# A change to a kernel

A Trainium2 kernel in raw Bass. Each change is traced through the code before it is run; then its result is given, and at the end why.

## The inputs

From the reference program:

~~~python
D_MODEL = 1024
BATCH = 1
SEQ = 256
DEPTH = 1
DIFF_HEADS = D_MODEL // 256
DIFF_QK_DIM = 64
DIFF_V_DIM = 2 * DIFF_QK_DIM
DIFF_WIDTH = DIFF_HEADS * DIFF_V_DIM
MOBA_HEADS = D_MODEL // 128
MOBA_HEAD_DIM = 64
MOBA_WIDTH = MOBA_HEADS * MOBA_HEAD_DIM
MOBA_BLOCK = 256
MOBA_TOPK = 3
MIX_WIDTH = DIFF_WIDTH + MOBA_WIDTH
Q_BLOCK = 128
DIFF_QK_COLS = DIFF_HEADS * 2 * DIFF_QK_DIM
IN_COLS = 2 * DIFF_QK_COLS + DIFF_WIDTH + 3 * MOBA_WIDTH
REL_BUCKETS = 32
REL_MAX_DIST = 128
N_BIAS_COLS = 2 * DIFF_HEADS + MOBA_HEADS
PEER_HEADS = 8
PEER_NKEYS = 128
PEER_N_EXPERTS = PEER_NKEYS * PEER_NKEYS
PEER_KEY_DIM = 128
PEER_TOPK = 16
PEER_CHUNK = 128
NORM_EPS = 1e-6
NEG_INF = -1e30
kernel_name = 'hymba_diffattn_moba_peer_block'
_drawn_inputs = setup_inputs
def setup_inputs(seed: int = 0) -> dict:
    key = jax.random.key(seed)
    ks = jax.random.split(key, 18)
    D = D_MODEL
    f32 = jnp.float32
    nrm = lambda k, shape, s: jax.random.normal(k, shape, f32) * s
    return {
        'x': nrm(ks[0], (BATCH, SEQ, D), 1.0),
        'c': nrm(ks[1], (BATCH, D), 1.0),
        'rel_bias': nrm(ks[2], (REL_BUCKETS, N_BIAS_COLS), 0.5),
        'w_ada': nrm(ks[3], (DEPTH, D, 6 * D), D ** -0.5),
        'b_ada': nrm(ks[4], (DEPTH, 6 * D), 0.02),
        'norm1_g': 1.0 + nrm(ks[5], (DEPTH, D), 0.05),
        'w_in': nrm(ks[6], (DEPTH, D, IN_COLS), D ** -0.5),
        'diff_lambda': nrm(ks[7], (DEPTH, 4, DIFF_QK_DIM), 0.1),
        'diff_subln_g': 1.0 + nrm(ks[8], (DEPTH, DIFF_V_DIM), 0.05),
        'w_out': nrm(ks[9], (DEPTH, MIX_WIDTH, D), MIX_WIDTH ** -0.5),
        'norm2_g': 1.0 + nrm(ks[10], (DEPTH, D), 0.05),
        'peer_wq': nrm(ks[11], (DEPTH, D, PEER_HEADS * 2 * PEER_KEY_DIM), D ** -0.5),
        'peer_keys': nrm(ks[12], (DEPTH, PEER_HEADS, 2, PEER_NKEYS, PEER_KEY_DIM), PEER_KEY_DIM ** -0.5),
        'peer_u': nrm(ks[13], (DEPTH, PEER_N_EXPERTS, D), D ** -0.5),
        'peer_v': nrm(ks[14], (DEPTH, PEER_N_EXPERTS, D), PEER_HEADS ** -0.5),
        'final_g': 1.0 + nrm(ks[15], (D,), 0.05),
    }
def setup_inputs(seed=0):
    import zlib
    import numpy as np
    out = dict(_drawn_inputs(seed))
    spreads = {}
    factors = {}
    for name, (base, spread) in spreads.items():
        noise = np.random.default_rng([zlib.crc32(name.encode()), seed]).standard_normal(out[name].shape)
        drawn = base * np.exp(spread * noise) if base else spread * noise
        out[name] = __import__('jax').numpy.asarray(drawn.astype(out[name].dtype))
    for name, factor in factors.items():
        out[name] = (out[name] * factor).astype(out[name].dtype)
    return out
~~~

## The kernel

This version passes the check below. Parts that the changes do not touch are left out, as marked.

~~~python
from contextlib import ExitStack
import concourse.bass as bass
from concourse import mybir
P = 128
D = 1024
SEQ = 256
DC = D // P
TT = SEQ // P
DIFF_HEADS = 4
MOBA_HEADS = 8
DH = 64
GW = 256
MAPS = 2 * DIFF_HEADS + MOBA_HEADS
PAIRS = MAPS // 2
UNITS = TT * PAIRS
REL_BUCKETS = 32
HEADS = 8
TOPK = 16
HK = HEADS * TOPK
KEYS = 128
LISTS = 2 * HEADS
BLOCKS = 128
HALF = BLOCKS // 2
RAW = 4
PARTS = 4
LATE = 12
EXP_AT = 44
TURN_AT = 56
GT = 4
GP = 2
GATE_SCALE = 2.0 ** 14
EPS = 1e-6
MASKED = -1e30
LAMBDA_INIT = 0.8 - 0.6
QK_SCALE = DH ** -0.5
TABLE = P - 1 + SEQ
LOG_BUCKETS = [16, 19, 21, 24, 27, 31, 35, 40, 46, 52, 59, 67, 77, 87, 99, 113]
PIECE = DC * D
ALU = mybir.AluOpType
ACT = mybir.ActivationFunctionType
AX = mybir.AxisListType
# ... lines 42 to 44 left out
U32 = mybir.dt.uint32
def spread(ap, dim, n):
    shape = list(ap.shape)
    shape.insert(dim, n)
    return ap.unsqueeze(dim).broadcast_to(shape)
def hybrid_peer_layer(nc, x, c_col, rel_t, w_ada, cols, b_row, lam, final_g,
                      w_in, w_out, wq, keys_t, u_t, v_b, out):
    base = (nc.sbuf_base + 31) // 32 * 32
    with ExitStack() as ctx:
        ctx.enter_context(nc.sbuf_tensor("arena", [P, 52900], F32))
        def at(name, word, shape, dt=F32):
            return nc.alloc_sbuf_tensor_at(name, shape, dt, offset=base + 4 * word)
        def sem(name):
            return ctx.enter_context(nc.semaphore(name))
        R = [0, PIECE, 2 * PIECE, 3 * PIECE, 4 * PIECE]
# ... lines 60 to 68 left out
        full = {n: at(n, w, [P, DC, D]) for n, w in place.items()}
# ... lines 70 to 80 left out
        score = at("score", R[3], [P, TT, LISTS, KEYS])
        qT = at("qT", R[3] + 4096, [P, LISTS, SEQ])
# ... lines 83 to 100 left out
        acc_g2 = at("acc_g2", RAW0, [P, D])
# ... lines 102 to 109 left out
        bias = at("bias", M0, [P, MAPS, SEQ])
        diff_out = at("diff_out", M0, [P, TT, 512])
        head_junk = at("head_junk", M0 + 1024, [P, TT * DIFF_HEADS, P])
        brow2 = at("brow2", M0, [1, D])
        keys = at("keys", M0 + 2048, [P, LISTS, KEYS])
# ... lines 115 to 128 left out
        def sm(name, shape):
            n = 1
            for s in shape[1:]:
                n *= s
            t = at(name, small[0], shape)
            small[0] += (n + 7) // 8 * 8
            return t
# ... lines 136 to 158 left out
        banks = ctx.enter_context(nc.psum_tensor("banks", [P, 8, 512], F32))
        bank = [banks[:, n, :] for n in range(8)]
        scratch = nc.dram_tensor("bias_table", [MAPS, TABLE], F32, kind="Internal")
        x_in, c_in, small_in, lam_sem, rel_in, g1row_in, g2row_in, fin_in = map(
            sem, ("x_in", "c_in", "small_in", "lam_sem", "rel_in", "g1row_in", "g2row_in", "fin_in"))
        part_in = [[sem(f"part_in{n}_{e}") for e in range(PARTS)] for n in range(2)]
        win0_in = [sem(f"win0_in{n}") for n in range(D // GW)]
        names = ("win1", "win2", "g1", "sc2", "sh2", "wo", "wq0", "g2", "wq1", "keys")
        loaded = {n: sem(f"loaded_{n}") for n in names}
        raw_full = [sem(f"raw_full{n}") for n in range(RAW)]
        table_built, table_out, bias_in, out_done = map(sem, ("table_built", "table_out", "bias_in", "out_done"))
        const_ready, ones_ready, pool_step = map(sem, ("const_ready", "ones_ready", "pool_step"))
        cact_ready, squared, rooted, diag_ready, lam_exp, lam_ready = map(
            sem, ("cact_ready", "squared", "rooted", "diag_ready", "lam_exp", "lam_ready"))
        v_step = sem("v_step")
        ada_step = sem("ada_step")
        sc1_ready, sh1_product, sh1_step, sh1_ready, mod_ready = map(
            sem, ("sc1_ready", "sh1_product", "sh1_step", "sh1_ready", "mod_ready"))
        var_ready, acc_ready, cols_ready, rows_ready, cols_read, rows_read = map(
            sem, ("var_ready", "acc_ready", "cols_ready", "rows_ready", "cols_read", "rows_read"))
        xT_ready, hT_even, hT_odd, h_high, h_split, proj_out = map(
            sem, ("xT_ready", "hT_even", "hT_odd", "h_high", "h_split", "proj_out"))
# ... lines 181 to 188 left out
        q_out, s_ready, s_out = map(sem, ("q_out", "s_ready", "s_out"))
# ... lines 190 to 196 left out
        block = ctx.enter_context(nc.Block())
        GROUPS = [(n, col) for n in ("win0", "win1", "win2", "wo", "wq0", "wq1") for col in range(0, D, GW)]
        N_IN, N_OUT = 12, 4
        WO, WQ = N_IN, N_IN + N_OUT
        GIVES = [(kind, n * (GW if kind == "v" else 2)) for n in range(4) for kind in "qkv"]
        STEPS = [(g, e, third) for g in range(N_IN) for e in range(2) for third in range(3)]
        FIRST = 21
        FILL = [5, 5, 5, 4, 5, 4, 5, 4, 5, 4, 5, 0]
        assert FIRST + sum(FILL) == len(STEPS) and len(FILL) == LATE
        def steps_at(a):
            return STEPS[FIRST + sum(FILL[:a]):FIRST + sum(FILL[:a + 1])]
        def done_at(a):
            return [g for g, e, third in steps_at(a) if (e, third) == (1, 2)]
        def early(g, a):
            return (g, 1, 2) in steps_at(a)[:3]
        def high_slot(w):
            return high_of[w % 2 if w < N_IN else 2 + w % 2]
        ADA = ["g1", "sc2", "sh2", "g2"]
        ada_w = {"g1": g1_w, "sc2": sc2_w, "sh2": sh2_w, "g2": g2_w}
        def unit(a):
            return a // 8, a // 2 % TT, a // 4 % 2 * 2 + a % 2
        def score_banks(a):
            return (3, 4) if a > LATE and a % 2 else (0, 1)
        def pT_bank(a):
            return 5 if a > LATE and a % 2 else 2
        def same_banks(a):
            return a if a <= LATE else a - 1
        def place_pairs(c):
            return c // 2, c % 2 * SEQ
        def place_h(c):
            return c // 4 * 2 + c % 2, c % 4 // 2 * SEQ
        def place_h2(c):
            return (c + 4) % 8, 0
        @block.sync
        def _(sp):
            def load(name, dst, src):
                sp.dma_start(dst[:, :, :], src).then_inc(loaded[name], 16)
            sp.dma_start(ccol[:, :], c_col).then_inc(c_in, 16)
            sp.dma_start(small_cols[:, :], cols).then_inc(small_in, 16)
            sp.dma_start(lam_in[:, :], lam.broadcast_to([P, 4 * DH])).then_inc(lam_sem, 16)
            sp.dma_start(xs[:, :, :], x.rearrange("(t p) d -> p t d", p=P)).then_inc(x_in, 16)
            for e in range(PARTS):
                c = slice(e * GW, (e + 1) * GW)
                for n, (dst, src) in ((1, (sh1_w, w_ada[0])), (0, (sc1_w, w_ada[1]))):
                    sp.dma_start(dst[:, :, c], src[:, :, c]).then_inc(part_in[n][e], 16)
            for g in range(D // GW):
                c = slice(g * GW, (g + 1) * GW)
                sp.dma_start(full["win0"][:, :, c], w_in[0][:, :, c]).then_inc(win0_in[g], 16)
            sp.wait_ge(sc1_ready, PARTS)
            load("win1", full["win1"], w_in[1])
            sp.wait_ge(table_out, 16)
            sp.dma_start(bias[:, :, :], bass.AP(tensor=scratch, offset=0, ap=[[1, P], [TABLE, MAPS], [1, SEQ]])
                         ).then_inc(bias_in, 16)
            sp.wait_ge(sh1_ready, PARTS)
            load("win2", full["win2"], w_in[2])
            sp.wait_ge(group_done, 4)
            load("g1", g1_w, w_ada[2])
            sp.wait_ge(group_done, 8)
            load("sc2", sc2_w, w_ada[4])
            sp.wait_ge(acc_ready, 1)
            load("wo", full["wo"], w_out)
            sp.wait_ge(group_done, N_IN)
            load("sh2", sh2_w, w_ada[3])
            sp.wait_ge(acc_ready, 2)
            load("wq0", full["wq0"], wq[0])
            sp.wait_ge(logits_ready, UNITS)
            load("keys", keys, keys_t)
            sp.wait_ge(nat_ready, TT)
            sp.dma_start(brow2[:, :], b_row[1:2, :]).then_inc(g2row_in, 16)
            sp.wait_ge(acc_ready, 3)
            load("wq1", full["wq1"], wq[1])
            sp.wait_ge(x1_ready, N_OUT)
            load("g2", g2_w, w_ada[5])
            sp.wait_ge(rows_ready, 3)
            sp.wait_ge(h2_split, DC // 2)
            for n in range(RAW):
# ... lines 273 to 288 left out
            for t in range(TT):
                sp.wait_ge(final_ready, t + 1)
                sp.dma_start(out[t * P:(t + 1) * P, :], xs[:, t, :]).then_inc(out_done, 16)
            sp.wait_ge(out_done, 16 * TT)
        @block.gpsimd
        def _(pool):
# ... lines 295 to 299 left out
            nc.gpsimd.affine_select(out=ident[:, :], in_=ident[:, :], compare_op=ALU.not_equal, fill=1.0,
                                    base=0, pattern=[[-1, P]], channel_multiplier=1).then_inc(const_ready, 1)
            nc.gpsimd.memset(table[:, 0:P - 1], MASKED).then_inc(table_built, 1)
            pool.wait_ge(rel_in, 16)
            half = REL_BUCKETS // 2
# ... lines 305 to 338 left out
            def low(n, s):
                pool.wait_ge(high_ready, n + 1)
                nc.gpsimd.tensor_tensor(split[:, s % 2, 1, :], raw[:, s, :],
                                        split[:, s % 2, 0, :].bitcast(F32), ALU.subtract).then_inc(low_ready, 1)
# ... lines 343 to 347 left out
        def _(sc):
# ... lines 349 to 358 left out
            nc.scalar.activation(lexp[:, :], lsum[:, :], ACT.Exp).then_inc(lam_exp, 1)
            def warm_table(n, func):
                sc.wait_ge(ones_ready, 1)
                nc.scalar.activation(warm[:, n:n + 1], ones[:, 0:1], func)
            def high_group(w):
                name, col = GROUPS[w]
                sc.wait_ge(win0_in[w] if name == "win0" else loaded[name], 16)
                if w >= 2:
                    sc.wait_ge(group_done, w - 1)
                nc.scalar.activation(high_slot(w)[:, :, :], full[name][:, :, col:col + GW], ACT.Copy
                                     ).then_inc(group_high, 1)
            def high_columns(dst, a, b, nth, place, src_ready, even, odd, done):
                c = 2 * b
                sc.wait_ge(mod_ready, nth)
                n, col = place(c)
                sc.wait_ge(src_ready, c + 1 if place is place_h2 else c // 4 * 4 + 4)
                nc.scalar.activation(hT[:, c, :], bank[n][:, col:col + SEQ], ACT.Identity, scale=a[:, 0, c:c + 1],
                                     bias=a[:, 1, c:c + 1]).then_inc(even, 1)
                sc.wait_ge(even, b + 1)
                sc.wait_ge(odd, b + 1)
                nc.scalar.activation(dst[:, 0, c:c + 2, :], hT[:, c:c + 2, :], ACT.Copy).then_inc(done, 1)
            def shift_products(e):
                sc.wait_ge(part_in[1][e], 16)
                for c in range(DC):
                    w = sh1_w[:, c, e * GW:(e + 1) * GW]
                    nc.scalar.activation(w, w, ACT.Copy, scale=cact[:, c:c + 1]).then_inc(sh1_product, 1)
            def proj_copy(g):
                sc.wait_ge(group_done, g + 1)
                kind, n = GIVES[g]
                src = bank[4 - g % 2]
                if kind == "v":
                    if g == 2:
                        sc.wait_ge(lam_ready, 2)
                        sc.wait_ge(table_out, 16)
                    nc.scalar.activation(v[:, :, n:n + GW], src.rearrange("p (t n) -> p t n", t=TT), ACT.Copy
                                         ).then_inc(proj_out, 1)
                else:
                    n += PAIRS if kind == "k" else 0
                    nc.scalar.activation(qk[:, n:n + 2, :].rearrange("p a s -> p (a s)"), src, ACT.Copy,
                                         scale=QK_SCALE if kind == "q" else 1.0).then_inc(proj_out, 1)
            def exps(a):
                nk = (unit(a)[1] + 1) * P
                sc.wait_ge(max_ready, a + 1)
                if a >= 2:
                    sc.wait_ge(pT_ready, a - 1)
                for m in range(2):
                    nc.scalar.activation(prob[:, a % 2, m, 0:nk], logit[:, a % 2, m, 0:nk], ACT.Exp,
                                         bias=nmax[:, a, m:m + 1], accum_out=psum_[:, a, m:m + 1]
                                         ).then_inc(exp_done, 1)
            def pT_copy(a):
                moba, t, _ = unit(a)
                n = (t + 1) * (1 + moba)
                sc.wait_ge(pT_ready, a + 1)
                if a >= 2:
                    sc.wait_ge(pv_done, a - 1)
                nc.scalar.activation(probT[:, a % 2, 0:n, :].rearrange("p n q -> p (n q)"),
                                     bank[pT_bank(a)][:, 0:n * P], ACT.Copy).then_inc(pT_out, 1)
# ... lines 416 to 428 left out
            for a in range(UNITS):
# ... lines 430 to 443 left out
                if a == 8:
                    sc.wait_ge(pv_done, 8)
                    nc.scalar.activation(diff_out[:, :, :], banks[:, 6:8, :], ACT.Copy).then_inc(pv_out, 1)
                if a == UNITS - 2:
                    sc.wait_ge(var_ready, 2)
                    nc.scalar.activation(hrs[:, :], hsq[:, :], ACT.Sqrt).then_inc(rooted, 1)
            sc.wait_ge(scores_ready, UNITS)
            for w in range(WO, WQ):
                high_group(w)
# ... lines 453 to 465 left out
            for g in range(LISTS // 2):
                sc.wait_ge(group_done, WQ + g + 1)
                nc.scalar.activation(qT[:, 2 * g:2 * g + 2, :].rearrange("p a s -> p (a s)"), bank[4 + g % 4],
                                     ACT.Copy).then_inc(q_out, 1)
                if WQ + g + 2 < len(GROUPS):
                    high_group(WQ + g + 2)
            warm_table(0, ACT.Gelu)
            for g in range(TT * LISTS // 4):
                t, l = g // 4, 4 * (g % 4)
                sc.wait_ge(s_ready, g + 1)
                nc.scalar.activation(score[:, t, l:l + 4, :].rearrange("p l n -> p (l n)"), bank[2 + g % 4],
                                     ACT.Copy).then_inc(s_out, 1)
            def high(n, s, i):
                sc.wait_ge(raw_full[s], i * (16 // RAW) + 16)
                if not (isinstance(n, int) and n < 2):
                    sc.wait_ge(block_used, n - 1)
                nc.scalar.activation(split[:, s % 2, 0, :], raw[:, s, :], ACT.Copy).then_inc(high_ready, 1)
            def gelu(n, s):
                sc.wait_ge(block_used, n + 1)
                nc.scalar.activation(act[:, bass.ds(n, 1), :].rearrange("p a s -> p (a s)"),
                                     bank[4 + s % 2][:, 0:SEQ], ACT.Gelu).then_inc(act_out, 1)
            def whigh(j, s):
                nc.scalar.activation(wsplit[:, s % 2, 0, :], act[:, bass.ds(j, 1), :].rearrange("p a s -> p (a s)"),
                                     ACT.Copy).then_inc(wh_ready, 1)
            def u_blocks(i):
                for s in range(RAW):
                    high(i + s, s, i)
                    if not (isinstance(i, int) and i + s == 0):
                        gelu(i + (s - 1), s - 1)
            u_blocks(0)
            with sc.Fori(1, EXP_AT // RAW) as turn:
                i = turn * RAW
                u_blocks(i)
# ... lines 499 to 534 left out
        def _(pe):
            def to_columns(src, done, chunks, place, scaled=False):
                for c in chunks:
                    for t in range(TT):
                        b, col = place(c)
                        dst, here = bank[b][:, col + t * P:col + (t + 1) * P], src[:, t, c * P:(c + 1) * P]
                        if scaled:
                            last = nc.tensor.matmul(dst, here, diag[:, t, :], start=True, stop=True)
                        else:
                            last = nc.tensor.transpose(dst, here, ident[:, :])
                    last.then_inc(done, 1)
            def first_columns(e):
                dst = bank[4 + e]
                for k, ready in enumerate((sc1_ready, sh1_ready)):
                    pe.wait_ge(ready, e + 1)
                    for n in range(2):
                        c = 2 * e + n
                        last = nc.tensor.matmul(dst[:, 2 * k + n:2 * k + n + 1], acc[:, 1 - k, c * P:(c + 1) * P],
                                                ones[:, 0:1], start=True, stop=True)
                last.then_inc(cols_ready, 1)
            def mod_column(k, col, two):
                pe.wait_ge(acc_ready, k + 1)
                for half in range(2):
                    for e in range(DC // 2):
                        c = half * DC // 2 + e
                        last = nc.tensor.matmul(bank[two[half]][:, col + e:col + e + 1],
                                                acc[:, k % 2, c * P:(c + 1) * P], ones[:, 0:1], start=True, stop=True)
                    last.then_inc(cols_ready, 1)
            def mod_row(src, brow, half, dst):
                cols = slice(half * 512, half * 512 + 512)
                nc.tensor.matmul(dst, ones[:, :], src[:, cols], start=True, stop=False)
                return nc.tensor.matmul(dst, ones[0:1, :], brow[0:1, cols], start=False, stop=True)
# ... lines 567 to 595 left out
            def group(w, x, dst, rows, x_split=None):
                for e in range(2):
                    for third in range(3):
                        group_step(w, x, dst, rows, e, third, x_split)
            def proj_step(g, e, third):
                if g >= 2 and (e, third) == (0, 0):
                    pe.wait_ge(proj_out, g - 1)
                group_step(g, hh, bank[4 - g % 2], GIVES[g][0] == "v", e, third, h_split if g == 0 else None)
            pe.wait_ge(diag_ready, TT)
# ... lines 605 to 609 left out
            def scores(a):
                moba, t, j = unit(a)
                j += DIFF_HEADS * moba
                nk = (t + 1) * P
                if a > 0:
                    pe.wait_ge(logits_ready, same_banks(a))
                for m in range(2):
                    rows = slice(m * DH, (m + 1) * DH)
                    last = nc.tensor.matmul(bank[score_banks(a)[m]][:, 0:nk], qk[rows, j, t * P:(t + 1) * P],
                                            qk[rows, PAIRS + j, 0:nk], start=True, stop=True)
                last.then_inc(scores_ready, 1)
            def transposes(a):
                moba, t, _ = unit(a)
                if moba:
                    pe.wait_ge(exp_done, 2 * (a + 1))
                else:
                    pe.wait_ge(attn_ready, a + 1)
                if a > 0:
                    pe.wait_ge(pT_out, same_banks(a))
                if a == LATE + 1:
                    pe.wait_ge(rows_read, 2)
                for m in range(1 + moba):
                    for kb in range(t + 1):
                        n = m * (t + 1) + kb
                        last = nc.tensor.transpose(bank[pT_bank(a)][:, n * P:(n + 1) * P],
                                                   prob[:, a % 2, m, kb * P:(kb + 1) * P], ident[:, :])
                last.then_inc(pT_ready, 1)
            def weigh(a):
                moba, t, j = unit(a)
                pe.wait_ge(pT_out, a + 1)
                if a == 8:
                    pe.wait_ge(pv_out, 1)
                for m in range(1 + moba):
                    w, c0 = (DH, (2 * j + m) * DH) if moba else (P, j * P)
                    v0 = 512 * moba + c0
                    for kb in range(t + 1):
                        last = nc.tensor.matmul(bank[6 + t][:, c0:c0 + w], probT[:, a % 2, m * (t + 1) + kb, :],
                                                v[:, kb, v0:v0 + w], start=(kb == 0), stop=(kb == t))
                last.then_inc(pv_done, 1)
            pe.wait_ge(const_ready, 2)
            pe.wait_ge(proj_out, 3)
            scores(0)
            for a in range(UNITS):
                for step in steps_at(a) if a < LATE else []:
                    proj_step(*step)
                if a in (7, 8):
                    pe.wait_ge(acc_ready, 1)
                    pe.wait_ge(g1row_in, 16)
                    if a == 8:
                        pe.wait_ge(rows_read, 1)
                    mod_row(acc[:, 0, :], brow1, a - 7, bank[5]).then_inc(rows_ready, 1)
                transposes(a)
                if a < LATE:
                    if a % 4 == 3:
                        pe.wait_ge(proj_out, 3 * (a // 4 + 2))
                    scores(a + 1)
                if LATE - 1 <= a < UNITS - 2:
                    scores(a + 2)
                if a >= 1:
                    weigh(a - 1)
            weigh(UNITS - 1)
            pe.wait_ge(nat_ready, TT)
            to_columns(nat, mixT_ready, range(DC // 2), place_pairs)
# ... lines 673 to 681 left out
            pe.wait_ge(cols_read, PARTS + 2)
            to_columns(xs, x2T_ready, range(DC // 2, DC), place_h2, scaled=True)
            for g in range(LISTS // 2):
                if g >= 4:
                    pe.wait_ge(q_out, g - 3)
                group(WQ + g, h2r, bank[4 + g % 4], False, h2_split if g == 0 else None)
            pe.wait_ge(acc_ready, 4)
            pe.wait_ge(g2row_in, 16)
            for half in range(2):
                last = mod_row(acc_g2, brow2, half, bank[half])
            last.then_inc(rows_ready, 1)
            pe.wait_ge(loaded["keys"], 16)
            pe.wait_ge(q_out, LISTS // 2)
            for g in range(TT * LISTS // 4):
                t = g // 4
                if g >= 4:
                    pe.wait_ge(s_out, g - 3)
                for e in range(4):
                    l = 4 * (g % 4) + e
                    last = nc.tensor.matmul(bank[2 + g % 4][:, e * P:(e + 1) * P], qT[:, l, t * P:(t + 1) * P],
                                            keys[:, l, :], start=True, stop=True)
                last.then_inc(s_ready, 1)
            def u_block(n, s):
                pe.wait_ge(high_ready, n + 1)
                if not (isinstance(n, int) and n < 2):
                    pe.wait_ge(act_out, n - 1)
                dst = bank[4 + s % 2][:, 0:SEQ]
                for c in range(DC):
                    w = split[:, s % 2, 0, c * P:(c + 1) * P]
                    nc.tensor.matmul(dst, w, h2r[:, 0, c, :], start=(c == 0), stop=False)
                    nc.tensor.matmul(dst, w, h2r[:, 1, c, :], start=False, stop=False)
                pe.wait_ge(low_ready, n + 1)
                for c in range(DC):
                    last = nc.tensor.matmul(dst, split[:, s % 2, 1, c * P:(c + 1) * P], h2r[:, 0, c, :],
                                            start=False, stop=(c == DC - 1))
                last.then_inc(block_used, 1)
            def gates(n, s):
                pe.wait_ge(onehot_ready, n + 1)
                if not (isinstance(n, int) and n < 2):
                    pe.wait_ge(gates_out, n - 1)
                for k in range(GT):
                    for e in range(GP):
                        last = nc.tensor.matmul(bank[6 + s % 2][:, k * HALF:(k + 1) * HALF], oh1[:, s % 2, k, :],
                                                oh2g[:, s % 2, k, e, :], start=(e == 0), stop=(e == GP - 1))
                last.then_inc(gates_ready, 1)
            def v_high(s, t, first=False):
                for e in range(2):
                    for half in range(2):
                        nc.tensor.matmul(bank[2 * t + half][:, :], wsplit[:, s % 2, e, t * P:(t + 1) * P],
                                         split[:, s % 2, 0, half * 512:half * 512 + 512],
                                         start=first and e == 0, stop=False, skip_group_check=True)
            def v_low(s, t, last_block=False):
                for half in range(2):
                    last = nc.tensor.matmul(bank[2 * t + half][:, :], wsplit[:, s % 2, 0, t * P:(t + 1) * P],
                                            split[:, s % 2, 1, half * 512:half * 512 + 512],
                                            start=False, stop=last_block, skip_group_check=True)
                return last
            def v_ready(j):
                pe.wait_ge(high_ready, j + (BLOCKS + 1))
                pe.wait_ge(wh_ready, j + 1)
                pe.wait_ge(wl_ready, j + 1)
            def v_block(j, s, first=False):
                v_ready(j)
                for t in range(TT):
                    v_high(s, t, first)
                pe.wait_ge(low_ready, j + (BLOCKS + 1))
                for t in range(TT):
                    last = v_low(s, t)
                last.then_inc(block_used, 1)
            pe.wait_ge(s_out, TT * LISTS // 4)
            for s in range(RAW):
                u_block(s, s)
            with pe.Fori(1, TURN_AT // RAW) as turn:
                i = turn * RAW
                for s in range(RAW):
                    u_block(i + s, s)
# ... lines 758 to 770 left out
            with pe.Fori(1, HALF // RAW) as turn:
                i = turn * RAW
                for s in range(RAW):
                    gates(i + s, s)
                    u_block(i + (HALF + s), s)
            pe.wait_ge(rows_read, 3)
            for s in range(RAW):
                gates(HALF + s, s)
                v_block(s, s, first=(s == 0))
            with pe.Fori(1, HALF // RAW) as turn:
                i = turn * RAW
                for s in range(RAW):
                    gates(i + (HALF + s), s)
# ... lines 784 to 796 left out
        def _(ve):
            steps = [0]
            ada_steps = [0]
            def link(ins):
                steps[0] += 1
                ins.then_inc(v_step, 1)
                ve.wait_ge(v_step, steps[0])
            def add_chunk(dst, w, c, done=None):
                if c == 0:
                    ins = nc.vector.tensor_scalar(dst, w[:, 0, :], cact[:, 0:1], None, ALU.mult)
                else:
                    ve.wait_ge(ada_step, ada_steps[0])
                    ins = nc.vector.scalar_tensor_tensor(out=dst, in0=w[:, c, :], scalar=cact[:, c:c + 1],
                                                         in1=dst, op0=ALU.mult, op1=ALU.add)
                if c < DC - 1:
                    ins.then_inc(ada_step, 1)
                    ada_steps[0] += 1
                else:
                    ins.then_inc(done, 1)
            def ada(k, chunks):
                dst = acc_g2[:, :] if k == 3 else acc[:, k % 2, :]
                for c in chunks:
                    if c == 0:
                        ve.wait_ge(loaded[ADA[k]], 16)
                        if k < 2:
                            ve.wait_ge(cols_ready, PARTS)
                        if k == 2:
                            ve.wait_ge(rows_ready, 2)
                    add_chunk(dst, ada_w[ADA[k]], c, acc_ready)
            def root(n, nth, count):
                ve.wait_ge(squared, count)
                if n == 1:
                    link(nc.vector.tensor_reduce(sq[:, 1, :], sq_cols[:, :, :], AX.X, ALU.add))
                nc.vector.tensor_scalar(sq[:, n, :], sq[:, n, :], 1.0 / D, EPS, ALU.mult, ALU.add
                                        ).then_inc(var_ready, 1)
                ve.wait_ge(rooted, nth)
                link(nc.vector.reciprocal(rstd[:, n, :], rstd[:, n, :]))
                for t in range(TT):
                    nc.vector.tensor_scalar(diag[:, t, :], ident[:, :], rstd[:, n, t:t + 1], None, ALU.mult
                                            ).then_inc(diag_ready, 1)
            def modulate(a, n, c, cols, nth):
                ve.wait_ge(cols_ready, nth)
                ve.wait_ge(small_in, 16)
                read = PARTS * n + (c.stop - 1) * (PARTS if n == 0 else 2) // DC + 1
                nc.vector.tensor_tensor(a[:, :, c], cols.rearrange("p (a c) -> p a c", a=2),
                                        bcol[:, 2 * n:2 * n + 2, c], ALU.add).then_inc(cols_read, 1)
                ve.wait_ge(cols_read, read)
                nc.vector.scalar_tensor_tensor(out=a[:, 0, c], in0=a[:, 0, c], scalar=1.0, in1=gain[:, n, c],
                                               op0=ALU.add, op1=ALU.mult).then_inc(mod_ready, 1)
            def odd_chunk(a, b, nth, place, src_ready, odd):
                c = 2 * b + 1
                ve.wait_ge(mod_ready, nth)
                n, col = place(c)
                ve.wait_ge(src_ready, c + 1 if place is place_h2 else c // 4 * 4 + 4)
                nc.vector.tensor_scalar(hT[:, c, :], bank[n][:, col:col + SEQ], a[:, 0, c:c + 1], a[:, 1, c:c + 1],
                                        ALU.mult, ALU.add).then_inc(odd, 1)
            def rest(dst, b, high, done):
                two = slice(2 * b, 2 * b + 2)
                ve.wait_ge(high, b + 1)
                nc.vector.tensor_tensor(dst[:, 1, two, :], hT[:, two, :], dst[:, 0, two, :].bitcast(F32),
                                        ALU.subtract).then_inc(done, 1)
# ... lines 858 to 867 left out
            def first_scale(e):
                ve.wait_ge(part_in[0][e], 16)
                cols = slice(e * GW, (e + 1) * GW)
                for c in range(DC):
                    add_chunk(acc[:, 1, cols], sc1_w[:, :, cols], c, sc1_ready)
            def first_pair(b):
                modulate(a1, 0, slice(2 * b, 2 * b + 2), bank[4 + b][:, 0:4], b + 1)
                odd_chunk(a1, b, b + 1, place_h, xT_ready, hT_odd)
# ... lines 876 to 889 left out
            def logits(a):
                moba, t, j = unit(a)
                nk = (t + 1) * P
                m0 = 2 * (j + DIFF_HEADS * moba)
                b0 = score_banks(a)[0]
                ve.wait_ge(scores_ready, a + 1)
                if a >= 2:
                    ve.wait_ge(exp_done, 2 * (a - 1))
                nc.vector.tensor_tensor(logit[:, a % 2, :, 0:nk], banks[:, b0:b0 + 2, 0:nk],
                                        bias[:, m0:m0 + 2, 0:nk][:, :, ::-1], ALU.add).then_inc(logits_ready, 1)
                ve.wait_ge(logits_ready, a + 1)
                nc.vector.tensor_reduce(nmax[:, a, :], logit[:, a % 2, :, 0:nk], AX.X, ALU.max,
                                        negate=True).then_inc(max_ready, 1)
            def combine(a):
                _, t, j = unit(a)
                nk = (t + 1) * P
                ve.wait_ge(exp_done, 2 * (a + 1))
                link(nc.vector.reciprocal(rsum[:, a, :], psum_[:, a, :]))
                link(nc.vector.tensor_scalar(rlam[:, a:a + 1], rsum[:, a, 1:2], neglam[:, 0:1], None, ALU.mult))
                link(nc.vector.tensor_scalar(prob[:, a % 2, 1, 0:nk], prob[:, a % 2, 1, 0:nk], rlam[:, a:a + 1],
                                             None, ALU.mult))
                nc.vector.scalar_tensor_tensor(out=prob[:, a % 2, 0, 0:nk], in0=prob[:, a % 2, 0, 0:nk],
                                               scalar=rsum[:, a, 0:1], in1=prob[:, a % 2, 1, 0:nk],
                                               op0=ALU.mult, op1=ALU.add).then_inc(attn_ready, 1)
            def row_copy(n, src, dst):
                ve.wait_ge(rows_ready, n)
                nc.vector.tensor_copy(dst, src).then_inc(rows_read, 1)
            ve.wait_ge(bias_in, 16)
            def first_gate(a):
                if 3 <= a < 7:
                    ada(0, range(2 * a - 6, 2 * a - 4))
                if a in (7, 8):
                    row_copy(a - 6, bank[5], g1b[:, (a - 7) * 512:(a - 6) * 512])
            for a in range(8):
# ... lines 924 to 927 left out
            for a in range(8, UNITS):
# ... lines 929 to 938 left out
                if a == UNITS - 1:
                    ve.wait_ge(rooted, 2)
                    link(nc.vector.reciprocal(hrs[:, :], hrs[:, :]))
                    for t in range(TT):
                        nc.vector.tensor_tensor(nat[:, t, 0:512].rearrange("p (h d) -> p h d", d=P),
                                                diff_out[:, t, :].rearrange("p (h d) -> p h d", d=P),
                                                spread(hrs[:, t * DIFF_HEADS:(t + 1) * DIFF_HEADS], 2, P), ALU.mult
                                                ).then_inc(nat_ready, 1)
            ve.wait_ge(exp_done, 2 * UNITS)
            link(nc.vector.reciprocal(rsum[:, 8:UNITS, :], psum_[:, 8:UNITS, :]))
            for t in range(TT):
# ... lines 950 to 983 left out
            ada(3, range(DC))
            ve.wait_ge(rows_ready, 3)
            nc.vector.tensor_scalar(g2b[:, :], banks[:, 0:2, :].rearrange("p b n -> p (b n)"), 1.0 / GATE_SCALE,
                                    None, ALU.mult).then_inc(rows_read, 1)
            def top16(vals, idx, src, n):
                for k in range(0, TOPK, 8):
                    for l in range(n):
                        last = nc.vector.max(vals[:, l, k:k + 8], src(l))
                    link(last)
                    for l in range(n):
                        last = nc.vector.max_index(idx[:, l, k:k + 8], vals[:, l, k:k + 8], src(l))
                    link(last)
                    if k + 8 < TOPK:
                        for l in range(n):
                            last = nc.vector.match_replace(src(l), vals[:, l, k:k + 8], src(l), -3.0e38)
                        link(last)
            for t in range(TT):
                ve.wait_ge(s_out, (t + 1) * LISTS // 4)
                if t == 0:
                    ve.wait_ge(s_ready, TT * LISTS // 4)
                top16(top_v, top_iu, lambda l: score[:, t, l, :], LISTS)
                link(nc.vector.tensor_copy(top_i[:, :, :], top_iu[:, :, :]))
                halves_v = top_v[:, :, :].rearrange("p (h two) k -> p two h k", two=2)
                halves_i = top_i[:, :, :].rearrange("p (h two) k -> p two h k", two=2)
# ... lines 1008 to 1039 left out
            for e in range(GP):
                link(nc.vector.tensor_copy(part_h[:, :, e], chosenT[:, 2, :]))
                if e < GP - 1:
                    link(nc.vector.tensor_tensor(chosenT[:, 2, :], chosenT[:, 2, :], part_h[:, :, e],
                                                 ALU.subtract))
            def onehots(q, s, half):
                n = q + half * HALF
                if not (isinstance(n, int) and n < 2):
                    ve.wait_ge(gates_ready, n - 1)
                toks = bass.ds(q * GT, GT)
                nc.vector.tensor_tensor(oh2[:, s % 2, :, :], spread(iota_h[:, half * HALF:(half + 1) * HALF], 1, GT),
                                        spread(keys_h[:, 1, toks], 2, HALF), ALU.is_equal).then_inc(oh2_ready, 1)
                nc.vector.tensor_tensor(oh1[:, s % 2, :, :], spread(iota_h[:, :], 1, GT),
                                        spread(keys_h[:, 0, toks], 2, KEYS), ALU.is_equal)
                ve.wait_ge(oh2_ready, n + 1)
                nc.vector.tensor_tensor(oh2g[:, s % 2, :, :, :], spread(oh2[:, s % 2, :, :], 2, GP),
                                        spread(part_h[:, toks, :], 3, HALF), ALU.mult).then_inc(onehot_ready, 1)
            def gate_acts(q, s, half):
                ve.wait_ge(gates_ready, q + (half * HALF + 1))
                dst = act[:, half * HALF:(half + 1) * HALF, bass.ds(q * GT, GT)]
                nc.vector.tensor_tensor(dst, bank[6 + s % 2][:, 0:GT * HALF].rearrange("p (k j) -> p j k", k=GT),
                                        dst, ALU.mult).then_inc(gates_out, 1)
            def wlow(j, s):
                ve.wait_ge(wh_ready, j + 1)
                nc.vector.tensor_tensor(wsplit[:, s % 2, 1, :], act[:, bass.ds(j, 1), :].rearrange("p a s -> p (a s)"),
                                        wsplit[:, s % 2, 0, :].bitcast(F32), ALU.subtract).then_inc(wl_ready, 1)
# ... lines 1066 to 1112 left out
def kernel(x, c, rel_bias, w_ada, b_ada, norm1_g, w_in, diff_lambda, diff_subln_g,
# ... lines 1114 to 1117 left out
    def wide(w):
        w = np.asarray(w)
        return np.ascontiguousarray(w.reshape(DC, P, -1, D).transpose(2, 1, 0, 3))
    def column(w):
        w = np.asarray(w)
        return np.ascontiguousarray(np.moveaxis(w.reshape(w.shape[:-1] + (DC, P)), -1, 0))
    def heads_first(w):
        w = np.asarray(w)
        return w.reshape(D, 2, 3, 2, GW).transpose(0, 1, 3, 2, 4).reshape(D, 3 * D)
# ... lines 1127 to 1147 left out
    aps = {k: nc.dram_tensor(f"in_{k}", a.shape, F32, kind="ExternalInput").ap() for k, a in rows.items()}
    out = nc.dram_tensor("out", (SEQ, D), F32, kind="ExternalOutput").ap()
# ... lines 1150 to 1153 left out
~~~

## The check

Each version is built for the chip and then run in the instruction-level simulator with its race detector on. The run must end, and the outputs must be finite and agree with the reference within bounds. A version can fail by a data race, a semaphore race, a deadlock, NaN or inf, wrong values, a read of memory that it has not written, or a refusal by the build. The simulator fills memory that was never written with NaN and refuses most reads of bytes that still belong to an earlier tile. The race detector takes semaphore waits and drains, with what follows from them, as order. Queue order serves between TensorE's matmuls and transposes, except in the row-tile case below; on another engine it does not order a compute instruction's write after an earlier compute instruction's read, whatever the distance. It also counts as data races, when nothing orders them, two engines on one PSUM bank and 32-partition quadrant, reads included; two matmuls from different row tiles of one tiling mode into one bank and quadrant; and two Pool instructions in which different Q7 cores both read or both write the same 16 partitions, the cores being counted from each operand's start partition. A wait on an engine's compute instruction covers its earlier compute instructions. Most reads of SBUF or PSUM bytes last written under another tensor's name are refused, padding included.

## Change 1, to the kernel above

~~~diff
--- before.py
+++ after.py
@@ -23,7 +23,7 @@
 HALF = BLOCKS // 2
 RAW = 4
 PARTS = 4
-LATE = 12
+LATE = 13
 EXP_AT = 44
 TURN_AT = 56
 GT = 4
@@ -162,8 +162,8 @@
         x_in, c_in, small_in, lam_sem, rel_in, g1row_in, g2row_in, fin_in = map(
             sem, ("x_in", "c_in", "small_in", "lam_sem", "rel_in", "g1row_in", "g2row_in", "fin_in"))
         part_in = [[sem(f"part_in{n}_{e}") for e in range(PARTS)] for n in range(2)]
-        win0_in = [sem(f"win0_in{n}") for n in range(D // GW)]
-        names = ("win1", "win2", "g1", "sc2", "sh2", "wo", "wq0", "g2", "wq1", "keys")
+        win_in = {n: [sem(f"{n}_in{g}") for g in range(D // GW)] for n in ("win0", "win1")}
+        names = ("win2", "g1", "sc2", "sh2", "wo", "wq0", "g2", "wq1", "keys")
         loaded = {n: sem(f"loaded_{n}") for n in names}
         raw_full = [sem(f"raw_full{n}") for n in range(RAW)]
         table_built, table_out, bias_in, out_done = map(sem, ("table_built", "table_out", "bias_in", "out_done"))
@@ -200,8 +200,8 @@
         WO, WQ = N_IN, N_IN + N_OUT
         GIVES = [(kind, n * (GW if kind == "v" else 2)) for n in range(4) for kind in "qkv"]
         STEPS = [(g, e, third) for g in range(N_IN) for e in range(2) for third in range(3)]
-        FIRST = 21
-        FILL = [5, 5, 5, 4, 5, 4, 5, 4, 5, 4, 5, 0]
+        FIRST = 15
+        FILL = [5, 4, 5, 4, 5, 4, 4, 4, 5, 4, 4, 5, 4]
         assert FIRST + sum(FILL) == len(STEPS) and len(FILL) == LATE
         def steps_at(a):
             return STEPS[FIRST + sum(FILL[:a]):FIRST + sum(FILL[:a + 1])]
@@ -216,11 +216,13 @@
         def unit(a):
             return a // 8, a // 2 % TT, a // 4 % 2 * 2 + a % 2
         def score_banks(a):
-            return (3, 4) if a > LATE and a % 2 else (0, 1)
+            return (3, 4) if a > LATE and (a - LATE) % 2 else (0, 1)
         def pT_bank(a):
-            return 5 if a > LATE and a % 2 else 2
+            return 5 if a > LATE and (a - LATE) % 2 else 2
         def same_banks(a):
             return a if a <= LATE else a - 1
+        def s_bank(g):
+            return (4, 5, 2, 3)[g % 4]
         def place_pairs(c):
             return c // 2, c % 2 * SEQ
         def place_h(c):
@@ -239,16 +241,23 @@
                 c = slice(e * GW, (e + 1) * GW)
                 for n, (dst, src) in ((1, (sh1_w, w_ada[0])), (0, (sc1_w, w_ada[1]))):
                     sp.dma_start(dst[:, :, c], src[:, :, c]).then_inc(part_in[n][e], 16)
-            for g in range(D // GW):
-                c = slice(g * GW, (g + 1) * GW)
-                sp.dma_start(full["win0"][:, :, c], w_in[0][:, :, c]).then_inc(win0_in[g], 16)
+            def load_groups(name, src):
+                for g in range(D // GW):
+                    c = slice(g * GW, (g + 1) * GW)
+                    sp.dma_start(full[name][:, :, c], src[:, :, c]).then_inc(win_in[name][g], 16)
+            def load_bias(kind):
+                m = kind * UNITS // 2
+                sp.dma_start(bias[:, m:m + MAPS // 2, :],
+                             bass.AP(tensor=scratch, offset=m * TABLE, ap=[[1, P], [TABLE, MAPS // 2], [1, SEQ]])
+                             ).then_inc(bias_in, 16)
+            load_groups("win0", w_in[0])
+            sp.wait_ge(table_out, 16)
+            load_bias(0)
             sp.wait_ge(sc1_ready, PARTS)
-            load("win1", full["win1"], w_in[1])
-            sp.wait_ge(table_out, 16)
-            sp.dma_start(bias[:, :, :], bass.AP(tensor=scratch, offset=0, ap=[[1, P], [TABLE, MAPS], [1, SEQ]])
-                         ).then_inc(bias_in, 16)
+            load_groups("win1", w_in[1])
             sp.wait_ge(sh1_ready, PARTS)
             load("win2", full["win2"], w_in[2])
+            load_bias(1)
             sp.wait_ge(group_done, 4)
             load("g1", g1_w, w_ada[2])
             sp.wait_ge(group_done, 8)
@@ -362,7 +371,7 @@
                 nc.scalar.activation(warm[:, n:n + 1], ones[:, 0:1], func)
             def high_group(w):
                 name, col = GROUPS[w]
-                sc.wait_ge(win0_in[w] if name == "win0" else loaded[name], 16)
+                sc.wait_ge(win_in[name][w % 4] if name in win_in else loaded[name], 16)
                 if w >= 2:
                     sc.wait_ge(group_done, w - 1)
                 nc.scalar.activation(high_slot(w)[:, :, :], full[name][:, :, col:col + GW], ACT.Copy
@@ -470,16 +479,18 @@
                 if WQ + g + 2 < len(GROUPS):
                     high_group(WQ + g + 2)
             warm_table(0, ACT.Gelu)
-            for g in range(TT * LISTS // 4):
-                t, l = g // 4, 4 * (g % 4)
-                sc.wait_ge(s_ready, g + 1)
-                nc.scalar.activation(score[:, t, l:l + 4, :].rearrange("p l n -> p (l n)"), bank[2 + g % 4],
-                                     ACT.Copy).then_inc(s_out, 1)
             def high(n, s, i):
                 sc.wait_ge(raw_full[s], i * (16 // RAW) + 16)
                 if not (isinstance(n, int) and n < 2):
                     sc.wait_ge(block_used, n - 1)
                 nc.scalar.activation(split[:, s % 2, 0, :], raw[:, s, :], ACT.Copy).then_inc(high_ready, 1)
+            for g in range(TT * LISTS // 4):
+                t, l = g % 2, 4 * (g // 2)
+                sc.wait_ge(s_ready, g + 1)
+                nc.scalar.activation(score[:, t, l:l + 4, :].rearrange("p l n -> p (l n)"), bank[s_bank(g)],
+                                     ACT.Copy).then_inc(s_out, 1)
+                if g in (3, 5):
+                    high((g - 3) // 2, (g - 3) // 2, 0)
             def gelu(n, s):
                 sc.wait_ge(block_used, n + 1)
                 nc.scalar.activation(act[:, bass.ds(n, 1), :].rearrange("p a s -> p (a s)"),
@@ -489,7 +500,8 @@
                                      ACT.Copy).then_inc(wh_ready, 1)
             def u_blocks(i):
                 for s in range(RAW):
-                    high(i + s, s, i)
+                    if not (isinstance(i, int) and i + s < 2):
+                        high(i + s, s, i)
                     if not (isinstance(i, int) and i + s == 0):
                         gelu(i + (s - 1), s - 1)
             u_blocks(0)
@@ -637,6 +649,8 @@
             def weigh(a):
                 moba, t, j = unit(a)
                 pe.wait_ge(pT_out, a + 1)
+                if a % 4 == 0:
+                    pe.wait_ge(proj_out, 3 * (a // 4 + 1))
                 if a == 8:
                     pe.wait_ge(pv_out, 1)
                 for m in range(1 + moba):
@@ -647,7 +661,7 @@
                                                 v[:, kb, v0:v0 + w], start=(kb == 0), stop=(kb == t))
                 last.then_inc(pv_done, 1)
             pe.wait_ge(const_ready, 2)
-            pe.wait_ge(proj_out, 3)
+            pe.wait_ge(proj_out, 2)
             scores(0)
             for a in range(UNITS):
                 for step in steps_at(a) if a < LATE else []:
@@ -661,8 +675,10 @@
                 transposes(a)
                 if a < LATE:
                     if a % 4 == 3:
-                        pe.wait_ge(proj_out, 3 * (a // 4 + 2))
+                        pe.wait_ge(proj_out, 3 * (a // 4 + 1) + 2)
                     scores(a + 1)
+                if a == LATE - 1:
+                    pe.wait_ge(proj_out, N_IN)
                 if LATE - 1 <= a < UNITS - 2:
                     scores(a + 2)
                 if a >= 1:
@@ -685,20 +701,22 @@
                 if g >= 4:
                     pe.wait_ge(q_out, g - 3)
                 group(WQ + g, h2r, bank[4 + g % 4], False, h2_split if g == 0 else None)
-            pe.wait_ge(acc_ready, 4)
-            pe.wait_ge(g2row_in, 16)
-            for half in range(2):
-                last = mod_row(acc_g2, brow2, half, bank[half])
-            last.then_inc(rows_ready, 1)
+                if g == 5:
+                    pe.wait_ge(acc_ready, 4)
+                    pe.wait_ge(g2row_in, 16)
+                    for half in range(2):
+                        last = mod_row(acc_g2, brow2, half, bank[half])
+                    last.then_inc(rows_ready, 1)
             pe.wait_ge(loaded["keys"], 16)
-            pe.wait_ge(q_out, LISTS // 2)
             for g in range(TT * LISTS // 4):
-                t = g // 4
+                t, four = g % 2, g // 2
+                if g in (0, 6):
+                    pe.wait_ge(q_out, 6 if g == 0 else LISTS // 2)
                 if g >= 4:
                     pe.wait_ge(s_out, g - 3)
                 for e in range(4):
-                    l = 4 * (g % 4) + e
-                    last = nc.tensor.matmul(bank[2 + g % 4][:, e * P:(e + 1) * P], qT[:, l, t * P:(t + 1) * P],
+                    l = 4 * four + e
+                    last = nc.tensor.matmul(bank[s_bank(g)][:, e * P:(e + 1) * P], qT[:, l, t * P:(t + 1) * P],
                                             keys[:, l, :], start=True, stop=True)
                 last.then_inc(s_ready, 1)
             def u_block(n, s):
@@ -748,7 +766,7 @@
                 for t in range(TT):
                     last = v_low(s, t)
                 last.then_inc(block_used, 1)
-            pe.wait_ge(s_out, TT * LISTS // 4)
+            pe.wait_ge(s_out, 6)
             for s in range(RAW):
                 u_block(s, s)
             with pe.Fori(1, TURN_AT // RAW) as turn:
@@ -774,6 +792,7 @@
                     gates(i + s, s)
                     u_block(i + (HALF + s), s)
             pe.wait_ge(rows_read, 3)
+            pe.wait_ge(s_out, TT * LISTS // 4)
             for s in range(RAW):
                 gates(HALF + s, s)
                 v_block(s, s, first=(s == 0))
@@ -895,6 +914,8 @@
                 ve.wait_ge(scores_ready, a + 1)
                 if a >= 2:
                     ve.wait_ge(exp_done, 2 * (a - 1))
+                if a == 8:
+                    ve.wait_ge(bias_in, 32)
                 nc.vector.tensor_tensor(logit[:, a % 2, :, 0:nk], banks[:, b0:b0 + 2, 0:nk],
                                         bias[:, m0:m0 + 2, 0:nk][:, :, ::-1], ALU.add).then_inc(logits_ready, 1)
                 ve.wait_ge(logits_ready, a + 1)
@@ -998,7 +1019,7 @@
                             last = nc.vector.match_replace(src(l), vals[:, l, k:k + 8], src(l), -3.0e38)
                         link(last)
             for t in range(TT):
-                ve.wait_ge(s_out, (t + 1) * LISTS // 4)
+                ve.wait_ge(s_out, TT * LISTS // 4 - 1 + t)
                 if t == 0:
                     ve.wait_ge(s_ready, TT * LISTS // 4)
                 top16(top_v, top_iu, lambda l: score[:, t, l, :], LISTS)
~~~

### Trace

1. Hunks in order.
 - `LATE` goes 12 to 13.
 - The `win0_in` list becomes `win_in`, giving win1 four semaphores of its own.
 - `FIRST`/`FILL` are new. `score_banks`/`pT_bank` take their parity from LATE, and `s_bank` gives (4,5,2,3).
 - Sync: win1 is loaded in groups. The bias load splits into `load_bias(0)` and `load_bias(1)`, both incrementing `bias_in`. The first half goes before the `sc1_ready` wait.
 - Scalar: `high_group` waits `win_in`. Score copies are reordered (t = g % 2), and `high(0)`, `high(1)` move in among them.
 - PE: weigh takes a `proj_out` wait and the waits before scores shrink. There is a wait at a == LATE-1. The g2 `mod_row` moves to q group g == 5. Score matmuls are reordered and the `s_out` wait is split into 6 and 8.
 - Vector: a `bias_in` 32 wait at a == 8, and top16 waits for `s_out` 7 + t.

2. FILL. The running sums are 5,9,14,18,23,27,31,35,40,44,48,53,57. 15 + 57 = 72 = 12·2·3, with 13 entries, so the assert holds.

3. Can PE wait for projections it has not issued? Group g ends at step 6(g+1).
 - Before scores(0) it needs `proj_out` 2, so 12 steps; 15 are meant to be issued (the loop itself is left out).
 - scores(4) at a=3 needs 5 groups, 30 steps; 33 are issued.
 - scores(8) at a=7 needs 8, 48 steps; 50 are issued. scores(12) at a=11 needs 11, 66 steps; 68 are issued.
 - weigh(0) at a=1 needs 18 steps of 24; weigh(4) at a=5 needs 36 of 42; weigh(8) at a=9 needs 54 of 59; weigh(12) at a=13 needs 72 of 72.
 The PE side has no cycle by itself. Scalar's interleaving of `proj_copy` is in left-out lines.

4. Do banks 3,4 clash with late projections? score_banks(13) is (0,1), score_banks(14) is (3,4), score_banks(15) is (0,1). scores(14) is issued at a=12 after `pe.wait_ge(proj_out, N_IN)`, so Scalar has read both projection banks. scores(15) waits `logits_ready` 14, which covers unit 13's read of banks 0,1. transposes(14) uses bank 5 after `rows_read` 2. transposes(15) uses bank 2 after `pT_out` 14, which covers unit 13's copy. These hold.

5. win1 groups: w = 4..7 gives w % 4 = 0..3, each with one DMA on its own semaphore. The wait for 16 is exact.

6. Bias halves. MAPS = 16 and UNITS = 16, so kind 0 writes maps 0..7 and kind 1 writes maps 8..15, from offsets 0 and 8·TABLE. Each half is [128, 8, 256], legal and in bounds. Units a < 8 use m0 = 2j, up to map 7; units a >= 8 use m0 = 2(j+4), maps 8..15. The ranges match.

7. Can the two increments on `bias_in` be told apart? Sync issues `load_bias(0)`, then waits `sc1_ready`, issues win1, waits `sh1_ready`, issues win2, and issues `load_bias(1)`. None of those waits is on `bias_in`. The waits printed count PARTS modulation steps: sc1_ready comes from `first_scale` on `part_in[0]` data, and the shift chain starts from `part_in[1]`. None of these shown waits needs bias data. So nothing shown makes the first bias DMA land before the second is issued.

8. Is the second issue held behind Vector's first wait? `ve.wait_ge(bias_in, 16)` stands after the first columns in Vector's stream, just before `first_gate`. Sync has no wait that depends on it before `load_bias(1)`: `sh1_ready` reaches 4 to feed `first_columns`, which the projections and that Vector point need. The wait can therefore still be pending while both DMAs are in flight.

9. What does 16 then mean? The skill's DMA page says completion is not FIFO per issuing engine, and that two DMAs in flight on one semaphore can fill each other's count. 16 may be reached by the second DMA's increments, or by a mix, while maps 0..7 are incomplete. logits(0) then reads `bias[:, 0:2]` without order. The wait for 32 at a == 8 is exact, but it comes too late for units 0..7. Before the change a single DMA incremented `bias_in`. This is a wait that different increments can meet. The other printed multi-DMA cases differ: `out_done` is only awaited at its full total, and `part_in`, `win_in` have one semaphore per DMA.

10. Late stage, q side. s groups 0..5 read lists 0..11, from q groups 0..5, after `q_out` 6; groups 6 and 7 wait for 8. Banks 4 and 5 were last read by q copies 4 and 5, within 6. Reusing a bank waits `s_out` g-3, the copy four groups before. Scalar's (t, l) match PE's.

11. `mod_row` into banks 0 and 1 at g == 5: the h2 columns there were consumed before group 0 completed its `h2_split` waits (inside group_step, left out). `acc_ready` 4 comes from `ada(3)`, which needs g2 loaded after `x1_ready`; nothing there needs later q groups.

12. u_block 0 and 1 write banks 4 and 5 after `s_out` 6, which covers s groups 4 and 5. v banks 0..3 wait for `s_out` 8. top16 t=0 needs groups 0,2,4,6, so 7; t=1 needs 8. Both counts are right.

13. `high(0)` and `high(1)` run after `s_ready` 4 and 6, and `rows_ready` 3 now releases raw loads while q groups 6,7 may run. Where split and the raw slots lie is in left-out lines, so overlap with weights or high slots stays open.

14. Weighing: the counts and banks close, and step 13 is only possible. The fault that the printed lines establish, and the earliest met, is `bias_in` shared by two unordered DMAs with a wait for 16. The race detector should report it as a semaphore race. The remaining doubt is whether the detector treats DMAs of one queue as ordered.

Verdict before the run: it fails with a semaphore race (chance of passing: 17 in 100).

### Result

The version failed with a semaphore race.

~~~text
SemaphoreRace: DVE (I-4014) waits for semaphore $139 bias_in >= 16, which can be met by SP (I-166) (incremented it to 16) and also by SP (I-174) (incremented it to 32): on hardware the wait may pass after either.
~~~

## Trying a fix

Step 9 found this: I-166 and I-174 are the two `load_bias` DMAs, and I-4014 is Vector's `bias_in` wait for 16. A repair must give each half its own count; a second semaphore does so while both loads stay in flight.

~~~diff
--- before.py
+++ after.py
@@ -167,5 +167,6 @@
         loaded = {n: sem(f"loaded_{n}") for n in names}
         raw_full = [sem(f"raw_full{n}") for n in range(RAW)]
-        table_built, table_out, bias_in, out_done = map(sem, ("table_built", "table_out", "bias_in", "out_done"))
+        table_built, table_out, bias_in, moba_bias_in, out_done = map(
+            sem, ("table_built", "table_out", "bias_in", "moba_bias_in", "out_done"))
         const_ready, ones_ready, pool_step = map(sem, ("const_ready", "ones_ready", "pool_step"))
         cact_ready, squared, rooted, diag_ready, lam_exp, lam_ready = map(
@@ -250,5 +251,5 @@
                 sp.dma_start(bias[:, m:m + MAPS // 2, :],
                              bass.AP(tensor=scratch, offset=m * TABLE, ap=[[1, P], [TABLE, MAPS // 2], [1, SEQ]])
-                             ).then_inc(bias_in, 16)
+                             ).then_inc((bias_in, moba_bias_in)[kind], 16)
             load_groups("win0", w_in[0])
             sp.wait_ge(table_out, 16)
@@ -916,5 +917,5 @@
                     ve.wait_ge(exp_done, 2 * (a - 1))
                 if a == 8:
-                    ve.wait_ge(bias_in, 32)
+                    ve.wait_ge(moba_bias_in, 16)
                 nc.vector.tensor_tensor(logit[:, a % 2, :, 0:nk], banks[:, b0:b0 + 2, 0:nk],
                                         bias[:, m0:m0 + 2, 0:nk][:, :, ::-1], ALU.add).then_inc(logits_ready, 1)
~~~

Each bias semaphore now has one DMA and one printed wait for its full 16, so neither load can satisfy the other's wait. One semaphore is added, and no instruction is moved, so no new cycle arises. What remains is a fault hidden behind the first: the raw loads released while q groups 6 and 7 run, the earlier first bias load, or Scalar's left-out interleaving. These rest on left-out lines, but a pass is likelier than not. Chance of passing: 72 in 100.

The patched version passed the check.

The pass confirms that the shared count was the fault reported and that nothing behind it fails the check; the version was not run on a chip. The patch cures it: each load has its own full count, no wait for order is added, and both bias halves stay separate and early. It gives up one more semaphore and none of the change's overlap. A count of its own for each half was not the only possible repair, as the text before the run had it: a first wait for 32, or a second load issued only after the first has landed, would also remove this race, but the one makes units 0 to 7 wait for the second half and the other holds the second load back.

## Why change 1 failed

Between DMAs' increments on one semaphore, one that a wait does not count is safe only when it is ordered after the wait or after the increments that the wait counts; the second bias load was ordered after neither. The Trainium skill's page on DMA gives the hardware side: completion is not FIFO per issuing engine, and two DMAs in flight on one semaphore can fill each other's count. Before the change one DMA loaded all of `bias` and was the only increment.

A chip could be harmed too: `logits(0)` would read maps not yet landed. How often the timing allows that, with win1 and win2 issued between, is not run.

The trace in hindsight. Step 7 decided it, by finding no wait that makes the first bias DMA land before the second is issued; steps 8 and 9 carried it to the pending wait and to units 0 to 7. The result settles the doubt of step 14: the two DMAs of Sync's queue are not taken as ordered. Step 13's open question on `split` and raw overlap is answered only for the checker, since the patched version keeps those lines and passes. Steps 3, 11 and 13 rested partly on left-out lines (the issue loop and Scalar's interleaving, `group_step`, buffer places).

To carry over. When one DMA is split into several that increment the same semaphore, check for every wait below the full total that each increment it does not count is ordered after the wait, or after the increments that it counts. Where neither holds, add such an order, wait for the full total, or give the parts separate semaphores.
